# A change to a kernel

A Trainium2 kernel in raw Bass. Each change is traced through the code before it is run; then its result is given, and at the end why.

## The inputs

From the reference program:

~~~python
D_MODEL = 1024
BATCH = 1
SEQ = 256
DEPTH = 2
N_MIXERS = 4
D_FF = 2816
NORM_EPS = 1e-6
GN_EPS = 1e-5
ROPE_THETA = 10000.0
Q_BLOCK = 128
NEG_INF = -1e30
A_HEADS = 16
A_HEAD_DIM = 64
A_PATTERNS = ((128, 1), (512, 4), (2048, 16))
A_GROUPS = len(A_PATTERNS)
A_WIDTH = A_GROUPS * A_HEADS * A_HEAD_DIM
B_HEADS = 16
B_NOPE = 64
B_ROPE = 32
B_QK = B_NOPE + B_ROPE
B_VDIM = 64
B_Q_RANK = 384
B_KV_RANK = 256
C_HEADS = 8
C_KDIM = 128
C_VDIM = 256
C_CHUNK = 128
D_WIDTH = 1024
D_BLOCKS = 4
D_BLOCK = D_WIDTH // D_BLOCKS
D_CONV = 4
LRU_C = 8.0
f32 = jnp.float32
CTX_LEN = 256
GRID_W = 64
MLP_HIDDEN = 4 * D_MODEL
N_MOD = 6
NEG_INF_2 = -1e30
ATTN_HEADS = 16
ATTN_KV_HEADS = 4
ATTN_GROUP = ATTN_HEADS // ATTN_KV_HEADS
HEAD_DIM = D_MODEL // ATTN_HEADS
WINDOW = 128
ATTN_BLOCK = 128
ROPE_BASE = 10000.0
ROPE_AXIS_DIM = HEAD_DIM // 2
ROPE_FREQS = ROPE_AXIS_DIM // 2
GLA_HEADS = 4
GLA_KEY_DIM = D_MODEL // 2
GLA_VAL_DIM = D_MODEL
GLA_DK = GLA_KEY_DIM // GLA_HEADS
def setup_inputs(seed=0):
    out = dict(first_inputs(seed))
    for name, value in second_inputs(seed + 1).items():
        if name != "x":
            out[name + "_2"] = value
    return out
def setup_inputs(seed=0):
    import zlib
    import numpy as np
    out = dict(_drawn_inputs(seed))
    spreads = {}
    factors = {'a_q_gain': 5.801,
     'a_k_gain': 6.342,
     'b_q_a_gain': 6.968,
     'b_kv_a_gain': 3.906,
     'b_q_gain': 7.056,
     'b_k_gain': 6.516,
     'g_pre_mix_2': 5.454,
     'g_post_mix_2': 28.539,
     'g_pre_mlp_2': 23.847,
     'g_post_mlp_2': 31.843,
     'attn_sink_2': 8.0,
     'gla_gate_bias_2': 4.216,
     'gla_g_norm_2': 56.04}
    for name, (base, spread) in spreads.items():
        noise = np.random.default_rng([zlib.crc32(name.encode()), seed]).standard_normal(out[name].shape)
        drawn = base * np.exp(spread * noise) if base else spread * noise
        out[name] = jnp.asarray(drawn.astype(out[name].dtype))
    for name, factor in factors.items():
        out[name] = (out[name] * factor).astype(out[name].dtype)
    return out
~~~

## The kernel

This version passes the check below. Parts that the changes do not touch are left out, as marked.

~~~python
import math
import numpy as np
import concourse.bass as bass
import concourse.mybir as mybir
from concourse.alu_op_type import AluOpType as ALU
F32 = mybir.dt.float32
F32R = mybir.dt.float32r
I32 = mybir.dt.int32
ACT = mybir.ActivationFunctionType
AX = mybir.AxisListType.X
D = 1024
KT = 8
# ... lines 13 to 16 left out
NW = 3
# ... lines 18 to 49 left out
        at = MASK_B + (0 if tb == 0 else 128)
# ... lines 51 to 69 left out
    for at, half in ((0, 32), (32, 16)):
# ... lines 71 to 79 left out
        self.handle, self.step, self.n, self.at = handle, step, 0, {}
        self.fresh = set()
    def up(self, key):
        assert key not in self.fresh, key
        self.fresh.add(key)
        self.n += self.step
        self.at[key] = self.n
        return self.handle, self.step
    def name(self, key):
        self.at[key] = self.n
class Idle:
    def then_inc(self, handle, step):
        return self
# ... lines 93 to 99 left out
    def wait_ge(self, signal, key):
        if self.counting:
            return
        value = signal.at[key]
        if self.past.get(signal, 0) < value:
            self.past[signal] = value
            self.e.wait_ge(signal.handle, value)
# ... lines 107 to 113 left out
class Program:
# ... lines 115 to 120 left out
        self.lin, self.turned, self.summed, self.spread = s["lin"], s["turned"], s["summed"], s["spread"]
        self.scored, self.weighed, self.modded, self.gla_mm = s["scored"], s["weighed"], s["modded"], s["gla_mm"]
        self.hi, self.r_act, self.xh, self.hh, self.silu = s["hi"], s["r_act"], s["xh"], s["hh"], s["silu"]
        self.sq_act, self.root, self.evac, self.expd, self.a_step, self.y_act = s["sq_act"], s["root"], s["evac"], s["expd"], s["a_step"], s["y_act"]
        self.lo, self.r_dve, self.col, self.xl, self.mean = s["lo"], s["r_dve"], s["col"], s["xl"], s["mean"]
        self.diag, self.rstd_, self.gated_, self.prod, self.res = s["diag"], s["rstd"], s["gated"], s["prod"], s["res"]
        self.maxed, self.rotated, self.emptied, self.o_done = s["maxed"], s["rotated"], s["emptied"], s["o_done"]
        self.v_step, self.y_dve, self.mod = s["v_step"], s["y_dve"], s["mod"]
        self.ones, self.sq, self.powd, self.mul, self.hl = s["ones"], s["sq"], s["powd"], s["mul"], s["hl"]
# ... lines 130 to 148 left out
        at = (nc.sbuf_base + 63) // 64 * 64
# ... lines 150 to 162 left out
        self.XHB = sb("XH", [128, 4096], F32R, x_at)[:].rearrange("p (h k t) -> p h k t", h=2, k=KT)
        self.XLB = sb("XL", [128, 4096], F32R, x_at + 16384)[:].rearrange("p (h k t) -> p h k t", h=2, k=KT)
        self.XH = [self.XHB[:, h] for h in range(2)]
        self.XL = [self.XLB[:, h] for h in range(2)]
# ... lines 167 to 203 left out
        self.PS = nc.alloc_psum_tensor("PS", [128, 8, 512], F32)
        I = self.CST
# ... lines 206 to 240 left out
        self.gQ = v(H, 0, [128, 1024]).rearrange("p (h t) -> p h t", h=4)
        self.gK = v(H, 1024, [128, 2048]).rearrange("p (h t) -> p h t", h=4)
# ... lines 243 to 245 left out
        self.gD = v(H, 11264, [32, 512])
# ... lines 247 to 264 left out
        self.nXF = [v(H, 4096 + 2048 * i, [128, 2048]) for i in range(2)]
# ... lines 266 to 273 left out
        self.bank, self.bank_of = [[] for _ in range(8)], {}
        self.pe_mods = self.modulation_pe()
# ... lines 276 to 307 left out
        self.dve_mods = self.modulation_dve()
# ... lines 309 to 336 left out
        at = [c for c, (src, nk, nn, tag) in enumerate(self.stream) if tag == "grid"][0]
        gla = [c for c, (src, nk, nn, tag) in enumerate(self.stream) if tag == "gla"][0]
# ... lines 339 to 351 left out
    def pe_chunk(self, src, nk, nn, tag=""):
        c = len(self.stream)
        self.stream.append((src, nk, nn, tag))
        view = lambda t: t[:, 0:nk * nn].rearrange("p (k n) -> p k n", k=nk)
        if tag == "mod":
            return c, view(self.raw[c % NRAW]), None
        self.parted.append(c)
        return c, view(self.WH[(len(self.parted) - 1) % NW]), view(self.WL[c % NRAW])
# ... lines 360 to 364 left out
    def act_part(self):
        act, q = self.act, self.act_split
        j = self.parted[q]
        _, nk, nn, _ = self.stream[j]
        act.wait_ge(self.raws[j % NRAW], j)
        if q >= NW:
            act.wait_ge(self.lin, self.parted[q - NW])
        act.e.activation(self.WH[q % NW][:, 0:nk * nn], self.raw[j % NRAW][:, 0:nk * nn], ACT.Copy).then_inc(*self.hi.up(j))
        self.act_split += 1
    def dve_begin(self, n=1, held=0):
        for i in range(n):
            self.dve_begun += 1
            while self.dve_split < len(self.parted) and self.parted[self.dve_split] < self.dve_begun + AHEAD - (held if i + 1 == n else 0):
                self.dve_part()
    def dve_part(self):
        dve, q = self.dve, self.dve_split
        j = self.parted[q]
        _, nk, nn, _ = self.stream[j]
        dve.wait_ge(self.hi, j)
        wh = self.WH[q % NW][:, 0:nk * nn]
        dve.e.tensor_tensor(self.WL[j % NRAW][:, 0:nk * nn], self.raw[j % NRAW][:, 0:nk * nn], wh.bitcast(F32), ALU.subtract).then_inc(*self.lo.up(j))
        self.dve_split += 1
    def pe_bank(self, b):
        for signal, key in self.bank[b]:
            self.pe.wait_ge(signal, key)
    def empties(self, banks, *by):
        for b in banks:
# ... lines 392 to 402 stand in the diff
        return lambda kt: (self.XH[h][:, kt, :], self.XL[h][:, kt, :], [(self.xl, (tag, kt))])
    def x_both(self, tags):
        return lambda kt: (self.XHB[:, :, kt, :], self.XLB[:, :, kt, :], [(self.xl, (t, kt)) for t in tags])
    def hidden(self, T, tag):
        if T == 512:
            part = lambda t, kt: t[:, kt * T:kt * T + T].rearrange("p (h t) -> p h t", h=2)
# ... lines 409 to 413 left out
    def pe_linear(self, src, x, b0, T, name, tag="", mid=None):
        pe = self.pe
        K, nn = src.shape
        nb, nk_all = nn // 128, K // 128
        step = 4 if nn > 256 else 8
        for k0 in range(0, nk_all, step):
            nk = min(step, nk_all - k0)
            c, wh, wl = self.pe_chunk(src[k0 * 128:(k0 + nk) * 128, :], nk, nn, tag)
            for b in range(nb):
                out = self.PS[:, b0 + b, 0:T]
                if T == 512:
                    out = self.PS[:, b0 + b, :].rearrange("p (h t) -> p h t", h=2)
                for k in range(nk):
                    kt = k0 + k
                    xh, xl, ready = x(kt)
                    pe.wait_ge(self.lo, c)
                    for signal, key in ready:
                        pe.wait_ge(signal, key)
                    if kt == 0:
                        self.pe_bank(b0 + b)
                    o = slice(b * 128, b * 128 + 128)
                    m = self.mm3(out, (wh[:, k, o], wl[:, k, o]), (xh, xl), kt == 0, kt == nk_all - 1)
            m.then_inc(*self.lin.up(c))
            if mid and k0 + 2 * step >= nk_all and k0 + step < nk_all:
                mid()
        self.lin.name(name)
    def pe_tokens(self, src, tag, h, b, at, name, wtag=""):
        pe = self.pe
        K, nn = src.shape
        c, wh, wl = self.pe_chunk(src, K // 128, nn, wtag)
        for tb in range(2):
            xs = slice(tb * 128, tb * 128 + 128)
            for k in range(KT):
                pe.wait_ge(self.lo, c)
                pe.wait_ge(self.xl, (tag, k))
# ... lines 449 to 453 left out
    def pe_sums(self, tag, h, q, SQ, signal, key, b, folded):
        pe = self.pe
        ks = [4 * q] if folded else range(4 * q, 4 * q + 4)
        for k in ks:
            pe.wait_ge(signal, key)
            pe.wait_ge(self.ones, "ones")
            if q == 0:
                self.pe_bank(b)
            m = self.mm(self.PS[:, b, 0:256], self.ONES, SQ[:, k, :], k == 0, q == 1 and k == ks[-1])
        m.then_inc(*self.summed.up((tag, q)))
        self.empties([b], (self.root, tag))
    def pe_cols(self, tag, b, sq):
        pe = self.pe
        self.pe_bank(b)
        for tb in range(2):
            for q in range(2):
                at = 2048 + 1024 * q + 128 * tb
                pe.wait_ge(self.sq, (sq, q))
# ... lines 472 to 474 left out
    def pe_spread(self, tag, h, b):
        pe = self.pe
        dg = self.std[:, 256 * h:256 * h + 256]
        for tb in range(2):
# ... lines 479 to 482 left out
            self.mm(self.PS[:, b, 256 + 128 * tb:384 + 128 * tb], self.ONES, dg[:, o], True, True).then_inc(*self.spread.up((tag, tb)))
    def dve_mean(self, tag, h, ps, summed):
        dve, T = self.dve, self.TR[:, 4 * h:4 * h + 4]
        dve.wait_ge(self.summed, summed)
        dve.e.tensor_scalar(T[:, 2:4], ps, 1.0 / D, EPS, ALU.mult, ALU.add).then_inc(*self.mean.up(tag))
    def act_root(self, tag, h, b):
        act = self.act
        act.wait_ge(self.summed, (tag, 1))
        act.e.activation(self.rstd[:, 256 * h:256 * h + 256], self.PS[:, b, 0:256], ACT.Sqrt, scale=1.0 / D, bias=self.MH[:, 8:9]).then_inc(*self.root.up(tag))
# ... lines 492 to 495 left out
    def pool_pow(self, tag, h):
        pool, T = self.pool, self.TR[:, 4 * h:4 * h + 4]
        pool.wait_ge(self.mean, tag)
        pool.wait_ge(self.ones, "ones")
        pool.e.tensor_tensor(T[:, 0:2], T[:, 2:4], self.MH[:, 0:2], ALU.pow).then_inc(*self.powd.up(tag))
# ... lines 501 to 513 left out
    def tiles(self, t):
        return t.rearrange("p (k t) -> p k t", k=KT)
# ... lines 516 to 534 left out
    def feed_pool(self, tag, q, ready, free):
        pool, R = self.pool, self.R[:, 1]
        SQ = self.TMP[:, 2048 + 1024 * q:3072 + 1024 * q].rearrange("p (k t) -> p k t", k=4)
# ... lines 538 to 544 left out
    def res_dve(self, tag, half, factor):
        dve, b0 = self.dve, 4 * half
# ... lines 547 to 618 left out
        dve, at = self.dve, 0
# ... lines 620 to 635 left out
        act.e.activation(self.hs, self.ang_r, ACT.Sin, scale=0.5).then_inc(*self.a_step.up("half"))
# ... lines 637 to 653 left out
        up = lambda key: self.v_step.up(key)
# ... lines 655 to 673 left out
            dve.e.scalar_tensor_tensor(r, n, -c, r if i else a, ALU.mult, ALU.add).then_inc(*up(("rest", i)))
# ... lines 675 to 698 left out
    def swiglu_pe(self, s):
# ... lines 700 to 704 left out
        for g in range(6):
            nn = 512 if g < 5 else 256
            nb = nn // 128
# ... lines 708 to 719 left out
        for half in range(2):
            mid = None
            if context and half == 0:
                SQ = self.tiles(self.TMP[:, 2048:4096])
# ... lines 724 to 726 left out
    def sg(self, s, nb):
# ... lines 728 to 731 left out
    def swiglu_act(self, s):
        act, tag = self.act, f"f{s}"
        for g in range(6):
            nb = 4 if g < 5 else 2
            sg, hf = self.sg(g % 2, nb), self.hf(g % 2, nb)
# ... lines 737 to 748 left out
        nxt, slot, at = self.FEEDS[s]
# ... lines 750 to 762 left out
                act.e.activation(self.tiles(self.TMP[:, 2048:4096])[:, 4 * half:4 * half + 4, :], self.R[:, 1, 4 * half:4 * half + 4, :], ACT.Square).then_inc(*self.sq_act.up(("grid", half)))
                if half == 0:
                    self.prenorm_act("ctx0", 0, 0, 0, self.tiles(self.TMP[:, 0:2048]))
    def swiglu_dve(self, s):
        dve, tag, PS = self.dve, f"f{s}", self.PS
        three = lambda t: t.rearrange("p (b t) -> p b t", t=256)
        rs = self.rstd[:, 256:512].unsqueeze(1)
        for g in range(6):
            nb = 4 if g < 5 else 2
            sg, hf = self.sg(g % 2, nb), self.hf(g % 2, nb)
# ... lines 773 to 790 left out
        nxt, slot, at = self.FEEDS[s]
# ... lines 792 to 800 left out
    def swiglu_pool(self, s):
# ... lines 802 to 805 left out
        for g in range(6):
            nb = 4 if g < 5 else 2
            sg, hf = self.sg(g % 2, nb), self.hf(g % 2, nb)
# ... lines 809 to 818 left out
        SQ = self.tiles(self.TMP[:, 2048:4096])
# ... lines 820 to 838 left out
    def prenorm_act(self, tag, h, l, sub, XF, mid=None):
        act = self.act
        bias = self.MOD[:, l, 24 * sub:24 * sub + 8, 1 - h]
        for k in range(KT):
            act.wait_ge(self.v_step, ("prenorm", tag, k))
            act.e.activation(self.XH[h][:, k, :], XF[:, k, :], ACT.Identity, bias=bias[:, k:k + 1]).then_inc(*self.xh.up((tag, k)))
            if mid and k == 1:
                mid()
    def prenorm_dve(self, tag, h, l, sub, XF, free, mid=None):
        dve = self.dve
        gain, bias = self.MA[:, l, 2 * sub, :, 1 - h], self.MOD[:, l, 24 * sub:24 * sub + 8, 1 - h]
        rs = self.rstd[:, 256 * h:256 * h + 256]
        dve.wait_ge(self.rstd_, tag)
        dve.wait_ge(self.mod, (l, 24 * sub // 4 + 3))
        for signal, key in free:
            dve.wait_ge(signal, key)
        for k in range(KT + 2):
            if k < KT:
                dve.e.scalar_tensor_tensor(XF[:, k, :], self.R[:, h, k, :], gain[:, k:k + 1], rs, ALU.mult, ALU.mult).then_inc(*self.v_step.up(("prenorm", tag, k)))
            if k >= 2:
                j = k - 2
                dve.wait_ge(self.xh, (tag, j))
                dve.e.scalar_tensor_tensor(self.XL[h][:, j, :], XF[:, j, :], bias[:, j:j + 1], self.XH[h][:, j, :].bitcast(F32), ALU.add, ALU.subtract).then_inc(*self.xl.up((tag, j)))
            if mid and k == 5:
                mid()
    def modulation_pe(self):
        pe, PS = self.pe, self.PS
# ... lines 866 to 873 left out
        before = None
        for l in range(2):
            w = self.A["w_mod_2"][l]
            for n in range(12):
                for k0 in (0, 4):
                    c, wr, _ = self.pe_chunk(w[k0 * 128:k0 * 128 + 512, n * 512:n * 512 + 512], 4, 512, "mod")
# ... lines 880 to 908 left out
    def fill_act(self, b):
        self.act_settle()
        self.act_mods.send(b)
# ... lines 912 to 929 left out
        before = None
# ... lines 931 to 940 left out
    def turn_o_pe(self, tag, O, ready, h):
        pe = self.pe
        for k2 in range(4):
            pe.wait_ge(*ready)
            self.pe_bank(k2)
            for k in range(2):
                for tb in range(2):
                    kt = 2 * k2 + k
# ... lines 949 to 998 left out
        at = (768 if tb else 1024) * j
# ... lines 1000 to 1002 left out
    def dilated_pe(self):
        pe, PS = self.pe, self.PS
        w_in, w_out = self.A["a_w_in"][0], self.A["a_w_out"][0]
# ... lines 1006 to 1123 left out
    def dilated_act(self):
        act, PS = self.act, self.PS
        nm, den, sq = self.small[:, 34:36], self.small[:, 40:48], self.aT[0]
# ... lines 1127 to 1151 left out
        def score(hs, s):
            hd, tb, _ = self.dil_step(s)
# ... lines 1154 to 1198 left out
        dve, PS = self.dve, self.PS
# ... lines 1200 to 1280 left out
    def dilated_pool(self):
        pool = self.pool
        ss, rs = self.small[:, 16:24], self.small[:, 24:32]
        XR, QR = [self.TMP[:, 512 * i:512 * i + 512] for i in range(2)], [self.TMP[:, 1024 + 512 * i:1536 + 512 * i] for i in range(2)]
# ... lines 1285 to 1287 left out
        emptied = None
        self.tokens_pow("dil")
        for hs in range(4):
            for i in range(9):
# ... lines 1292 to 1301 left out
                emptied = ("dil", kind, hs, g)
# ... lines 1303 to 1322 left out
    def latent_pe(self):
        pe, PS = self.pe, self.PS
        w_in, w_qu, w_kvu, w_out = (self.A[n][0] for n in ("b_w_in", "b_w_q_up", "b_w_kv_up", "b_w_out"))
# ... lines 1326 to 1335 left out
        for _ in range(FILL_LATENTS):
# ... lines 1337 to 1345 left out
        def up(src, kt0, nk, nn, b0, name):
            c, wh, wl = self.pe_chunk(src, nk, nn)
            for tb in range(2):
                xs = slice(tb * 128, tb * 128 + 128)
                for k in range(nk):
                    pe.wait_ge(self.lo, c)
                    pe.wait_ge(self.xl, ("latc", kt0 + k))
                    if k == 0:
                        self.pe_bank(b0 + tb)
                    m = self.mm3(PS[:, b0 + tb, 0:nn], (self.bCH[:, kt0 + k, xs], self.bCL[:, kt0 + k, xs]), (wh[:, k, :], wl[:, k, :]), k == 0, k == nk - 1)
            m.then_inc(*self.lin.up(c))
            self.lin.name(name)
# ... lines 1358 to 1435 left out
    def latent_act(self):
        act, PS, sm, CQ = self.act, self.PS, self.small, self.bCQ
# ... lines 1438 to 1440 left out
        SQ = [self.bT[0], self.bT3]
# ... lines 1442 to 1451 left out
        before = (self.evac, ("lat", "in", 2))
# ... lines 1453 to 1461 left out
        for _ in range(FILL_LATENTS):
# ... lines 1463 to 1530 left out
    def latent_dve(self):
        dve, PS, sm, CQ = self.dve, self.PS, self.small, self.bCQ
# ... lines 1533 to 1537 left out
        SQ, XR = [self.bT[0], self.bT3], [four(self.bT[1]), four(self.TMP[:, 2048:2816])]
# ... lines 1539 to 1549 left out
        for _ in range(FILL_LATENTS):
# ... lines 1551 to 1606 left out
        def turn_p(hs, hd):
# ... lines 1608 to 1611 left out
            dve.e.tensor_copy(self.bPT[hd % 2], PS[:, b, 0:384]).then_inc(*self.emptied.up(("lat", "p", hs, hd)))
# ... lines 1613 to 1660 left out
    def latent_pool(self):
# ... lines 1662 to 1665 left out
        XR = [four(self.bT[1]), four(self.TMP[:, 2048:2816])]
# ... lines 1667 to 1672 left out
        pool.wait_ge(self.sq_act, ("lat", "c", 1, 1))
        for i, d in enumerate((384, 256)):
            rstd(ss[:, 2 * i:2 * i + 2], rs[:, 2 * i:2 * i + 2], 2, d, ("c", i))
        def head_norm(w, hs):
            pool.wait_ge(self.v_step, ("lat", "sums", hs) if w else ("lat", "sum", 0, hs))
            if hs:
                pool.wait_ge(self.emptied, ("lat", ("q", "k")[w], hs - 1))
            rstd(ss8[w], rs8[w], 8, 96, (w, hs))
        def rotate(w, hs):
# ... lines 1682 to 1692 left out
            pool.wait_ge(self.emptied, ("lat", ("q", "k")[w], hs))
# ... lines 1694 to 1702 left out
    def pe_halves(self, src, tags, out, hooks, name, tag=""):
        pe = self.pe
        blocks = [self.pe_chunk(src[512 * i:512 * i + 512, :], 4, 512, tag) for i in range(2)]
        for h in (1, 0):
            for kt in range(KT):
                c, wh, wl = blocks[kt // 4]
                for b in range(4):
                    bank, at = out(h, b)
                    pe.wait_ge(self.lo, c)
                    pe.wait_ge(self.xl, (tags[h], kt))
# ... lines 1713 to 1723 stand in the diff
    def y_made(self, first, key):
        return (self.y_act if first else self.y_dve), key
    def to_y_act(self, key, half, h, p, lin, first, last, free=()):
        act = self.act
        y, SQ = self.y_of(half, h)
        for signal, k in free:
            act.wait_ge(signal, k)
        if first:
            act.wait_ge(self.lin, lin)
            if last:
                act.e.activation(SQ, p, ACT.Square).then_inc(*self.sq_act.up(key))
            act.e.activation(y, p, ACT.Copy).then_inc(*self.y_act.up(key))
        elif last:
            act.wait_ge(self.y_dve, key)
            act.e.activation(SQ, y, ACT.Square).then_inc(*self.sq_act.up(key))
    def to_y_dve(self, key, half, h, p, lin, before):
        dve = self.dve
        y, _ = self.y_of(half, h)
# ... lines 1742 to 1744 left out
    def y_fold_pool(self, key, h):
        self.pool.wait_ge(self.sq_act, key)
        self.pool_fold(self.y_of(0, h)[1], key)
    def gated_dve(self, tag, h, q, l, sub, rms, y):
# ... lines 1749 to 1753 left out
        dve.wait_ge(self.mod, (l, 6 * sub + 5))
# ... lines 1755 to 1760 left out
    def last_products_pe(self, t, src, xs, tags, first):
        YSQ = [self.tiles(self.TMP[:, 2048 * h:2048 * h + 2048]) for h in range(2)]
        SQ = self.tiles(self.nSQ[0])
        self.pe_linear(src[:, 0:512], xs, 0, 512, (t, "o", 0))
        self.empties(range(4), self.y_made(first, (t, 0, 0)))
        def hooks():
            yield
# ... lines 1768 to 1774 stand in the diff
            self.pe_sums(t + "y1", 1, 1, YSQ[1], self.sq_act, (t, 1, 1), 0, False)
            yield
            yield
        self.pe_halves_of(src[:, 512:1024], xs, tags, lambda h, b: ((4 if h else 6) + b // 2, 256 * (b % 2)), hooks(), (t, "o", 1))
# ... lines 1779 to 1791 stand in the diff
        next(hooks, None)
        for h in (1, 0):
            for b in range(4):
                bank, at = out(h, b)
                for kt in range(KT):
                    c, wh, wl = blocks[kt // 4]
                    xh, xl, ready = xs(kt)
                    pe.wait_ge(self.lo, c)
# ... lines 1800 to 1816 left out
    def last_products_act(self, t, first, l, sub, free):
        self.act_begin(2)
        for h in (1, 0):
            self.to_y_act((t, 0, h), 0, h, self.y_banks(0, h), (t, "o", 0), first, True, free)
        self.act_begin(2, 1)
        self.to_y_act((t, 1, 1), 1, 1, self.y_banks(1, 1), ((t, "o", 1), 1), first, True)
        self.act_root(t + "y1", 1, 0)
        self.act_part()
        self.squares_act(t + "n1", 1, self.tiles(self.TMP[:, 2048:4096]), [[(self.res, (t, 1, q))] for q in range(2)])
# ... lines 1826 to 1834 stand in the diff
    def rest_act(self, t, l, sub):
        self.squares_act(t + "n0", 0, self.tiles(self.nSQ[0]), [[(self.res, (t, 0, q))] for q in range(2)])
        self.act_root(t + "n0", 0, 6)
        self.prenorm_act(t + "n0", 0, *self.next_norm(l, sub), self.tiles(self.nXF[0]))
    def last_products_dve(self, t, first, l, sub, before):
        PS = self.PS
        self.dve_begin(2)
        if not first:
            for h in (1, 0):
                self.to_y_dve((t, 0, h), 0, h, self.y_banks(0, h), (t, "o", 0), before(0, h))
        self.dve_begin(2, 1)
        if not first:
            self.to_y_dve((t, 1, 1), 1, 1, self.y_banks(1, 1), ((t, "o", 1), 1), before(1, 1))
        self.dve_invert(t + "y1", 1)
        for q in range(2):
            self.gated_dve(t, 1, q, l, sub, t + "y1", self.y_made(first, (t, q, 1)))
        self.dve_part()
        if not first:
# ... lines 1853 to 1864 stand in the diff
        for h in (1, 0):
            self.y_fold_pool((t, 0, h), h)
    def last_product_pe(self, t, src, xs, first, nxt):
        SQ = self.tiles(self.TMP[:, 2048:4096])
        for half in range(2):
            early = (lambda: self.pe_sums(t + "y1", 1, 0, SQ, self.sq, (t, 0, 1), 0, True)) if half else None
            self.pe_linear(src[:, half * 512:half * 512 + 512], xs, 4 * half, 256, (t, "o", half), mid=early)
# ... lines 1872 to 1876 left out
                self.pe_sums(t + "n1", 1, q, self.tiles(self.nSQ[1]), self.sq_act, (t + "n1", q), 4, False)
# ... lines 1878 to 1884 left out
            self.squares_act(t + "n1", 1, self.tiles(self.nSQ[1]), [[(self.res, (t, 1, q))] for q in range(2)])
# ... lines 1886 to 1888 left out
            self.prenorm_act(t + "n1", 1, *self.next_norm(l, sub), self.tiles(self.nXF[1]))
    def last_product_dve(self, t, first, l, sub, n_chunks, nxt, before):
        PS = self.PS
# ... lines 1892 to 1901 left out
            self.prenorm_dve(t + "n1", 1, *self.next_norm(l, sub), self.tiles(self.nXF[1]), [(self.lin, (t, "o", 1))])
    def last_product_pool(self, t, nxt):
        self.y_fold_pool((t, 0, 1), 1)
    def mlp_pe(self, l):
        w_in, w_out = self.A["w_mlp_in_2"][l], self.A["w_mlp_out_2"][l]
        T = 256 if l else 512
        per, nb = 4096 // T, 1024 // T
        xs = self.x_of("glan1", 1) if l else self.x_both(("gridn1", "gridn0"))
        for grp in range(32 // per):
            for i in range(per // 4):
                b0 = 4 * (i % 2)
# ... lines 1913 to 1919 stand in the diff
                    self.empties(range(b0 + j, b0 + j + nb), (self.evac, ("mlp", l, grp, (4 * i + j) // nb)))
            src = w_out[grp * per * 128:(grp + 1) * per * 128, :]
            H = self.hidden(T, lambda kt: ("mlp", l, grp, kt // nb))
            if (grp + 1) * per == 32:
                if l == 0:
                    self.rest_mlp = self.last_products_pe("mlp0", src, H, None, False)
                else:
                    self.last_product_pe("mlp1", src, H, False, False)
                break
# ... lines 1929 to 1934 stand in the diff
        per, nb = 4096 // T, 1024 // T
        HH = self.HH if l else self.mHH
        u = 0
        for grp in range(32 // per):
            for i in range(per // 4):
                b0 = 4 * (i % 2)
# ... lines 1941 to 1946 stand in the diff
                    sg, hf = self.sg(s, 4), self.hf(s, 4)
                    act.wait_ge(self.lin, ("mlp", l, grp, "in", i))
                    if u > 2:
                        act.wait_ge(self.mul, self.mlp_key(l, u - 3))
                    elif u == 1:
                        act.wait_ge(self.summed, ("glan1", 1) if l else ("gridn0", 1))
                    act.e.activation(sg.rearrange("p (b t) -> p b t", b=nb), self.PS[:, b0 + j:b0 + j + nb, 0:T], ACT.Relu).then_inc(*self.evac.up(("mlp", l, grp, v)))
                    act.wait_ge(self.mul, ("mlp", l, grp, v))
                    if i + j == 0:
                        act.wait_ge(self.lin, ("mlp", l, grp - 1, "out", 1)) if grp else act.wait_ge(self.xl, ("glan1", 7) if l else ("gridn0", 7))
                    act.e.activation(HH[:, v * 1024:v * 1024 + 1024], hf, ACT.Copy).then_inc(*self.hh.up(("mlp", l, grp, v)))
            if (grp + 1) * per == 32:
                free = [(self.hl, ("mlp", l, grp, 3))]
                if l == 0:
                    self.last_products_act("mlp0", False, 0, 1, free)
# ... lines 1962 to 1964 left out
            for half in range(2):
                self.act_begin(per // 4)
                if grp == 0:
                    for i, h in ((1, 1), (0, 0)) if l == 0 else ((0, 1),):
                        self.to_y_act(("mlp", l, grp, half, h), half, h, self.PS[:, 4 * half:4 * half + 4, 256 * i:256 * i + 256], ("mlp", l, grp, "out", half), True, False)
    def mlp_key(self, l, u):
        return ("mlp", l, u // 4, u % 4)
    def mlp_dve(self, l):
        per = 16 if l else 8
        for grp in range(32 // per):
# ... lines 1975 to 1980 stand in the diff
            if (grp + 1) * per == 32:
                if l == 0:
                    self.last_products_dve("mlp0", False, 0, 1, before)
                else:
                    self.last_product_dve("mlp1", False, 1, 1, 4, False, before)
# ... lines 1986 to 1991 left out
    def mlp_pool(self, l):
        pool = self.pool
        T = 256 if l else 512
        per, nb = 4096 // T, 1024 // T
        HH, HL = (self.HH, self.HL) if l else (self.mHH, self.mHL)
        u = 0
        for grp in range(32 // per):
            for v in range(4):
                s = u % 2
                u += 1
                sg, hf = self.sg(s, 4), self.hf(s, 4)
# ... lines 2003 to 2007 left out
                pool.e.tensor_tensor(hf, sg, sg, ALU.mult).then_inc(*self.mul.up(key))
# ... lines 2009 to 2016 left out
    def grid_sp(self):
        self.sp.wait_ge(self.xl, ("dilo", 6))
# ... lines 2019 to 2021 left out
    def grid_pe(self):
        pe, PS, TMP = self.pe, self.PS, self.TMP
# ... lines 2024 to 2027 left out
        def proj(n, b0):
            c, wh, wl = self.pe_chunk(w_qkv[:, 256 * n:256 * n + 256], 8, 256, "grid")
            for tb in range(4):
                h, o = tb // 2, tb % 2
                xs = slice(o * 128, o * 128 + 128)
                for k in range(KT):
                    pe.wait_ge(self.lo, c)
                    pe.wait_ge(self.xl, (tags[h], k))
# ... lines 2036 to 2046 left out
        SQ = self.tiles(TMP[:, 2048:4096])
# ... lines 2048 to 2130 left out
        for _ in queries(0):
# ... lines 2132 to 2147 left out
        self.rest_grid = self.last_products_pe("grid", w_o, self.x_both(("go0", "go1")), None, True)
    def grid_act(self):
        act, PS, TMP = self.act, self.PS, self.TMP
# ... lines 2151 to 2157 left out
        self.prenorm_act("grid", 1, 0, 0, self.tiles(TMP[:, 0:2048]))
# ... lines 2159 to 2220 left out
        for _ in queries(0):
# ... lines 2222 to 2248 left out
    def grid_dve(self):
        dve, PS = self.dve, self.PS
# ... lines 2251 to 2254 left out
        dve.e.tensor_scalar(sk8, self.small[:, 232:248], 8.0, None, ALU.mult).then_inc(*self.v_step.up(("grid", "sink")))
        self.dve_begin()
        self.dve_invert("grid", 1)
        self.prenorm_dve("grid", 1, 0, 0, self.tiles(self.TMP[:, 0:2048]), [(self.res, ("f3", 1))])
        for g in range(4):
            dve.wait_ge(self.turned, ("grid", "k", g))
            dve.e.tensor_copy(self.cKT[:, g, :], PS[:, 4 + g % 2, :]).then_inc(*self.emptied.up(("grid", "k", g)))
# ... lines 2262 to 2271 left out
                dve.e.tensor_tensor_reduce(self.cSM[u][:, 0:n], PS[:, b, 0:n], self.CST[:, 512 * o:512 * o + n], 1.0, sk8[:, 4 * g + hd:4 * g + hd + 1], ALU.add, ALU.max, mx[seg][:, c:c + 1]).then_inc(*self.maxed.up(("grid", g, i)))
            dve.wait_ge(self.maxed, ("grid", g, i0 + 1))
            dve.e.tensor_scalar(nm[seg][:, c - 1:c + 1], mx[seg][:, c - 1:c + 1], -0.125, None, ALU.mult).then_inc(*self.v_step.up(("grid", "neg", g, i0)))
# ... lines 2275 to 2278 left out
                dve.e.tensor_tensor(e8.rearrange("p (o h) -> p o h", o=2), nm[seg].rearrange("p (o h) -> p o h", o=2), sinks, ALU.add).then_inc(*self.v_step.up(("grid", "sinks", g, seg)))
        def turn_p(g, i):
# ... lines 2281 to 2286 left out
            dve.e.tensor_copy(self.cPT[1][:, 0:n * 128], PS[:, self.bank_of["grid", "p", g, i], 0:n * 128]).then_inc(*self.emptied.up(("grid", "p", g, i)))
        def recips(g, seg):
            dve.wait_ge(self.expd, ("grid", "sinks", g, seg))
            dve.e.tensor_tensor(dens[seg], dens[seg], e8, ALU.add).then_inc(*self.v_step.up(("grid", "sum", g, seg)))
# ... lines 2291 to 2298 left out
            dve.e.tensor_tensor(O, O, PS[:, self.bank_of["grid", "r", g, seg], :].rearrange("p (k t) -> p k t", k=2), ALU.mult).then_inc(*self.o_done.up(("grid", g, seg)))
# ... lines 2300 to 2344 left out
                pool.e.tensor_tensor(x[:, b], x[:, b], C[:, b].unsqueeze(1).to_broadcast([128, 4, 64]), ALU.mult).then_inc(*self.p_step.up(("grid", "cos", n, b)))
# ... lines 2346 to 2350 left out
    def gla_sp(self):
        sp, A = self.sp, self.A
        wd = self.gWD.rearrange("p (k e r) -> p k e r", e=2, k=KT)
        sp.wait_ge(self.xl, ("go1", 6))
# ... lines 2355 to 2357 left out
        for d in range(2):
            sp.e.dma_start(wd[:, :, d, :], A["gla_w_gate_down_2"][0, d].rearrange("(k p) r -> p k r", p=128)).then_inc(*self.ld_gate.up(("down", d)))
        sp.wait_ge(self.p_step, ("gla", "up"))
        for d in range(2):
            sp.e.dma_start(self.gUP[16 * d:16 * d + 16, d, :], A["gla_w_gate_up_2"][0, d]).then_inc(*self.ld_gate.up(("up", d)))
        sp.e.dma_start(self.gnr, A["gla_g_norm_2"][0].partition_broadcast(128)).then_inc(*self.ld_gate.up("gate"))
    def gla_pe(self):
        pe, PS = self.pe, self.PS
# ... lines 2366 to 2383 stand in the diff
                pe.wait_ge(self.lo, c)
                for tb in tbs:
                    h, xs = tb // 2, slice(tb % 2 * 128, tb % 2 * 128 + 128)
                    for k in range(4):
                        kt = k0 + k
                        if kt == 0:
# ... lines 2390 to 2393 left out
        def gates(h):
            for z in range(2):
                d = z
                pe.wait_ge(self.emptied, ("gla", "down"))
                pe.wait_ge(self.ld_gate, "gate")
                self.pe_bank(z)
                self.mm(PS[:, z, :], self.gUP[:, d, h * 128:h * 128 + 128], self.gD, True, True).then_inc(*self.gla_mm.up(("gates", h, d)))
# ... lines 2401 to 2405 left out
        def out_gate(h):
            c, wh, wl = self.pe_chunk(w[:, 2048 + 256 * h:2304 + 256 * h], 8, 256, "gla")
            for tb in range(2):
                xs = slice(tb * 128, tb * 128 + 128)
                for k in range(KT):
                    pe.wait_ge(self.lo, c)
# ... lines 2412 to 2428 left out
        def chunks(h, d, fill):
# ... lines 2430 to 2434 left out
            for tb in range(2):
                o = slice(tb * 128, tb * 128 + 128)
                self.mm(PS[:, b, o], self.gki[d][:, o], gqd[:, o], True, True).then_inc(*self.scored.up(("gla", h, d, tb)))
# ... lines 2438 to 2456 left out
        def result(h):
            for tb in range(2):
# ... lines 2459 to 2462 left out
                for d in range(2):
                    pe.wait_ge(self.emptied, ("gla", "at", h, d))
# ... lines 2465 to 2499 left out
    def gla_x(self, h):
        i = min(h, 1)
        return self.gA[i], self.gN[i], self.gB[i], self.gX[i]
    def gla_act(self):
        act, PS = self.act, self.PS
# ... lines 2505 to 2519 stand in the diff
                z = d
                bias = self.COL[:, 213 + 4 * d + h:214 + 4 * d + h]
                act.wait_ge(self.gla_mm, ("gates", h, d))
                if h > 1:
                    for e in range(2):
# ... lines 2525 to 2530 left out
            act.e.activation(a, a, ACT.Exp, scale=-1.0).then_inc(*self.a_step.up(("gla", "exp", h)))
# ... lines 2532 to 2535 left out
            for d in range(2):
# ... lines 2537 to 2540 left out
                act.e.activation(self.gla_dec(h, d), tot, ACT.Exp, scale=1 / 16).then_inc(*self.a_step.up(("gla", "dec", h, d)))
# ... lines 2542 to 2544 left out
            for d in range(2):
# ... lines 2546 to 2550 left out
                act.e.activation(xs[d], xs[d], ACT.Exp, scale=1 / 16).then_inc(*self.a_step.up(("gla", "ke", h, d)))
                act.e.activation(a[:, d, 0:256], B[d][:, 256:512], ACT.Exp, scale=1 / 16).then_inc(*self.a_step.up(("gla", "qd", h, d)))
                act.e.activation(a[:, d, 256:512], B[d][:, 256:512], ACT.Exp, scale=-1 / 16).then_inc(*self.a_step.up(("gla", "ki", h, d)))
            yield
        values = lambda n: act.e.activation(self.gV[:, :, 512 * n:512 * n + 512], PS[:, 4 * n:4 * n + 4, :], ACT.Copy).then_inc(*self.evac.up(("gla", "v", n)))
# ... lines 2556 to 2569 left out
        def turn_keys(h, d):
# ... lines 2571 to 2573 left out
            act.e.activation(self.gKE[d].rearrange("p b d -> p (b d)"), PS[:, 2 + d, :], ACT.Copy).then_inc(*self.evac.up(("gla", "ke", h, d)))
        def result(h):
            junk = self.std[:, 0:256]
            for tb in range(2):
                act.wait_ge(self.weighed, ("gla", h))
                if h or tb:
                    act.wait_ge(self.sq_act, ("gla head", h, 0) if tb else ("gla head", h - 1, 1))
                if h:
                    act.wait_ge(self.norm, ("gla", h - 1, tb))
                act.e.activation(junk, PS[:, 6, 256 * tb:256 * tb + 256], ACT.Square, accum_out=ss[:, tb:tb + 1]).then_inc(*self.sq_act.up(("gla head", h, tb)))
# ... lines 2584 to 2603 left out
    def gla_dve(self):
        dve, PS = self.dve, self.PS
        lat = lambda v: v[:, 256:512].rearrange("p (c t) -> p c t", t=64)
        rs = self.small[:, 178:180]
        TRI = self.TRI.rearrange("p (e t) -> p e t", e=2)
        self.rest_dve("mlp0", False, 0, 1)
        dve.wait_ge(self.a_step, ("gla", "down"))
# ... lines 2611 to 2617 stand in the diff
            for d in range(2):
                z = d
                bias = self.COL[:, 213 + 4 * d + h:214 + 4 * d + h]
                dve.wait_ge(self.a_step, ("gla", "abs", h, d))
                dve.e.tensor_scalar(g[:, d, :], PS[:, z, :], bias, 0.0, ALU.add, ALU.min).then_inc(*self.v_step.up(("gla", "least", h, d)))
            yield
# ... lines 2624 to 2641 left out
            for d in range(2):
# ... lines 2643 to 2646 left out
                dve.e.tensor_tensor(self.gki[d], self.gK[:, h, 256:512], a[:, d, 256:512], ALU.mult).then_inc(*self.v_step.up(("gla", "ki", h, d)))
# ... lines 2648 to 2657 left out
        def chunks(h, d, ahead):
# ... lines 2659 to 2666 left out
            t.then_inc(*self.emptied.up(("gla", "at", h, d)))
# ... lines 2668 to 2680 left out
        def result(h):
            dve.wait_ge(self.sq_act, ("gla head", h, 1))
# ... lines 2683 to 2799 left out
~~~

## The check

Each version is built for the chip and then run in the instruction-level simulator with its race detector on. The run must end, and the outputs must be finite and agree with the reference within bounds. A version can fail by a data race, a semaphore race, a deadlock, NaN or inf, wrong values, a read of memory that it has not written, or a refusal by the build. The simulator fills memory that was never written with NaN and refuses most reads of bytes that still belong to an earlier tile.

## Change 1, to the kernel above

~~~diff
--- before.py
+++ after.py
@@ -392,11 +392,11 @@
             self.bank[b] = by
     def mm(self, out, l, r, start, stop, skip=False):
         return self.pe.e.matmul(out, l, r, start=start, stop=stop, skip_group_check=skip)
-    def mm3(self, out, l, r, start, stop):
+    def mm3(self, out, l, r, start, stop, skip=False):
         (lh, ll), (rh, rl) = l, r
-        self.mm(out, lh, rh, start, False)
-        self.mm(out, lh, rl, False, False)
-        return self.mm(out, ll, rh, False, stop)
+        self.mm(out, lh, rh, start, False, skip)
+        self.mm(out, lh, rl, False, False, skip)
+        return self.mm(out, ll, rh, False, stop, skip)
     def tr(self, out, i, n=128):
         return self.pe.e.transpose(out, i, self.ident if n == 128 else self.CST[0:n, IDENT:IDENT + n])
     def x_of(self, tag, h):
@@ -1713,11 +1713,14 @@
                     if kt == 0:
                         self.pe_bank(bank)
                     o = slice(b * 128, b * 128 + 128)
-                    m = self.mm3(self.PS[:, bank, at:at + 256], (wh[:, kt % 4, o], wl[:, kt % 4, o]), (self.XH[h][:, kt, :], self.XL[h][:, kt, :]), kt == 0, kt == KT - 1)
+                    m = self.mm3(self.PS[:, bank, at:at + 256], (wh[:, kt % 4, o], wl[:, kt % 4, o]), (self.XH[h][:, kt, :], self.XL[h][:, kt, :]), kt == 0, kt == KT - 1, True)
+                if kt == 3:
+                    if h == 0:
+                        m.then_inc(*self.lin.up(c))
+                    next(hooks, None)
             m.then_inc(*self.lin.up((name, h)))
             next(hooks, None)
-        for c, _, _ in blocks:
-            self.lin.name(c)
+        self.lin.name(c)
         self.lin.name(name)
     def y_of(self, half, h):
         return self.Y[:, h, 4 * half:4 * half + 4, :], self.tiles(self.TMP[:, 2048 * h:2048 * h + 2048])[:, 4 * half:4 * half + 4, :]
@@ -1768,7 +1771,6 @@
             yield
             self.pe_sums(t + "y1", 1, 0, YSQ[1], self.sq, (t, 0, 1), 0, True)
             yield
-            self.pe_sums(t + "y0", 0, 0, YSQ[0], self.sq, (t, 0, 0), 2, True)
             yield
             self.empties([4, 5], self.y_made(first, (t, 1, 1)))
             yield
@@ -1779,13 +1781,16 @@
         self.empties([6, 7], self.y_made(first, (t, 1, 0)))
         for q in range(2):
             self.pe_sums(t + "n1", 1, q, YSQ[1], self.sq_act, (t + "n1", q), 4, False)
-        self.pe_mods.send((1, 6))
-        self.pe_sums(t + "y0", 0, 1, YSQ[0], self.sq_act, (t, 1, 0), 2, False)
-        def rest():
+        self.pe_sums(t + "y0", 0, 0, YSQ[0], self.sq, (t, 0, 0), 5, True)
+        self.pe_sums(t + "y0", 0, 1, YSQ[0], self.sq_act, (t, 1, 0), 5, False)
+        self.pe_mods.send((4, 7))
+        def rest(wait):
+            for _ in range(wait):
+                yield
             for q in range(2):
                 self.pe_sums(t + "n0", 0, q, SQ, self.sq_act, (t + "n0", q), 6, False)
             yield
-        return rest()
+        return rest
     def pe_halves_of(self, src, xs, tags, out, hooks, name):
         pe = self.pe
         blocks = [self.pe_chunk(src[512 * i:512 * i + 512, :], 4, 512) for i in range(2)]
@@ -1826,9 +1831,9 @@
         self.act_part()
         self.act_root(t + "n1", 1, 4)
         self.to_y_act((t, 1, 0), 1, 0, self.y_banks(1, 0), ((t, "o", 1), 0), first, True)
-        self.fill_act(1)
+        self.fill_act(4)
         self.act.wait_ge(self.lin, ((t, "o", 1), 0))
-        self.prenorm_act(t + "n1", 1, *self.next_norm(l, sub), self.tiles(self.nXF[1]), lambda: self.act_root(t + "y0", 0, 2))
+        self.prenorm_act(t + "n1", 1, *self.next_norm(l, sub), self.tiles(self.nXF[1]), lambda: self.act_root(t + "y0", 0, 5))
         self.act_settle()
     def next_norm(self, l, sub):
         return (l, 1) if sub == 0 else (l + 1, 0)
@@ -1853,12 +1858,14 @@
             self.to_y_dve((t, 1, 0), 1, 0, self.y_banks(1, 0), ((t, "o", 1), 0), before(1, 0))
         self.dve_part()
         self.dve_invert(t + "n1", 1)
-        self.prenorm_dve(t + "n1", 1, *self.next_norm(l, sub), self.tiles(self.nXF[1]), [(self.lin, ((t, "o", 1), 0))], lambda: self.dve_mods.send(6))
+        self.prenorm_dve(t + "n1", 1, *self.next_norm(l, sub), self.tiles(self.nXF[1]), [(self.lin, ((t, "o", 1), 0))], lambda: self.dve_mods.send(7))
     def rest_dve(self, t, first, l, sub):
+        self.dve_begin(2, 1)
         self.dve_invert(t + "y0", 0)
         for q in range(2):
             self.gated_dve(t, 0, q, l, sub, t + "y0", self.y_made(first, (t, q, 0)))
-        self.dve_begin(2, 1)
+        if not first:
+            self.dve_part()
         self.dve_invert(t + "n0", 0)
         self.prenorm_dve(t + "n0", 0, *self.next_norm(l, sub), self.tiles(self.nXF[0]), [])
     def last_products_pool(self, t):
@@ -1913,7 +1920,13 @@
                 c0 = (grp * per + 4 * i) * 128
                 name = ("mlp", l, grp, "in", i)
                 if l == 0 and grp + i == 0:
-                    self.pe_halves(w_in[:, c0:c0 + 512], {1: "gridn1", 0: "gridn0"}, lambda h, b: (b, 256 * h), self.rest_grid, name)
+                    self.mlp_first(w_in, name)
+                    for b in range(4):
+                        self.empties([b], (self.evac, ("mlp", 0, 0, b // nb)))
+                        self.empties([4 + b], (self.evac, ("mlp", 0, 0, (4 + b) // nb)))
+                    continue
+                elif l == 0 and grp == 0 and i == 1:
+                    continue
                 else:
                     self.pe_linear(w_in[:, c0:c0 + 512], xs, b0, T, name)
                 for j in range(0, 4, nb):
@@ -1929,6 +1942,37 @@
             for half in range(2):
                 self.pe_linear(src[:, half * 512:half * 512 + 512], H, 4 * half, T, ("mlp", l, grp, "out", half))
                 self.empties(range(4 * half, 4 * half + 4), self.y_made(grp == 0, ("mlp", l, grp, half, 1 if l else 0)))
+    def mlp_first(self, w_in, name):
+        pe = self.pe
+        tags, hooks = {1: "gridn1", 0: "gridn0"}, self.rest_grid(0)
+        chunks = [self.pe_chunk(w_in[512 * (i % 2):512 * (i % 2) + 512, 512 * (i // 2):512 * (i // 2) + 512], 4, 512) for i in range(4)]
+        for h in (1, 0):
+            for i in range(3):
+                c, wh, wl = chunks[i]
+                for k in range(4):
+                    kt = 4 * (i % 2) + k
+                    for b in range(4):
+                        bank = 4 * (i // 2) + b
+                        pe.wait_ge(self.lo, c)
+                        pe.wait_ge(self.xl, (tags[h], kt))
+                        if kt == 0:
+                            self.pe_bank(bank)
+                        o = slice(b * 128, b * 128 + 128)
+                        m = self.mm3(self.PS[:, bank, 256 * h:256 * h + 256], (wh[:, k, o], wl[:, k, o]), (self.XH[h][:, kt, :], self.XL[h][:, kt, :]), kt == 0, kt == KT - 1, True)
+                if h == 0:
+                    m.then_inc(*self.lin.up(c))
+                    if i == 1:
+                        self.lin.name(name)
+            if h == 1:
+                next(hooks)
+        c, wh, wl = chunks[3]
+        for b in range(4):
+            for k in range(4):
+                pe.wait_ge(self.lo, c)
+                o = slice(b * 128, b * 128 + 128)
+                m = self.mm3(self.PS[:, 4 + b, :].rearrange("p (h t) -> p h t", h=2), (wh[:, k, o], wl[:, k, o]), (self.XHB[:, :, 4 + k, :], self.XLB[:, :, 4 + k, :]), False, k == 3, True)
+        m.then_inc(*self.lin.up(c))
+        self.lin.name(name[:-1] + (1,))
     def mlp_act(self, l):
         act = self.act
         T = 256 if l else 512
@@ -1941,6 +1985,7 @@
                 self.act_begin(2, 1 if l == 0 and grp + i == 0 else 0)
                 if l == 0 and grp + i == 0:
                     self.rest_act("grid", 0, 0)
+                    self.act_part()
                 for j in range(0, 4, nb):
                     s, v = u % 2, (4 * i + j) // nb
                     u += 1
@@ -1975,6 +2020,7 @@
             for i in range(per // 4):
                 if l == 0 and grp + i == 0:
                     self.rest_dve("grid", True, 0, 0)
+                    self.dve_part()
                 else:
                     self.dve_begin(2)
             before = lambda half, h: self.y_made(grp == 1, ("mlp", l, grp - 1, half, h))
@@ -2366,18 +2412,18 @@
         w, w_o = self.A["gla_w_in_2"][0], self.A["gla_w_o_2"][0]
         tags = {1: "mlp0n1", 0: "mlp0n0"}
         TRI = self.TRI
-        self.pe_halves(w[:, 512:1024], tags, lambda h, b: (b, 256 * h), self.rest_mlp, ("gla", "k"), "gla")
-        self.empties(range(4), (self.evac, ("gla", "k")))
+        self.pe_linear(w[:, 0:512], self.x_of("mlp0n1", 1), 0, 256, ("gla", "q"), "gla")
+        self.empties(range(4), (self.evac, ("gla", "q")))
+        self.pe_halves(w[:, 512:1024], tags, lambda h, b: (4 + b, 256 * h), self.rest_mlp(0), ("gla", "k"), "gla")
+        self.empties(range(4, 8), (self.evac, ("gla", "k")))
         pe.wait_ge(self.v_step, ("gla", "down"))
-        self.pe_bank(7)
+        self.pe_bank(3)
         for k in range(KT):
             xh, xl, _ = self.x_both(("mlp0n1", "mlp0n0"))(k)
             lhs = [t[:, k].rearrange("p e r -> p (e r)") for t in (self.GDH, self.GDL)]
-            m = self.mm3(PS[0:32, 7, :].rearrange("p (h t) -> p h t", h=2), lhs, (xh, xl), k == 0, k == KT - 1)
+            m = self.mm3(PS[0:32, 3, :].rearrange("p (h t) -> p h t", h=2), lhs, (xh, xl), k == 0, k == KT - 1)
         m.then_inc(*self.gla_mm.up("down"))
-        self.empties([7], (self.emptied, ("gla", "down")))
-        self.pe_linear(w[:, 0:512], self.x_of("mlp0n1", 1), 4, 256, ("gla", "q"), "gla")
-        self.empties(range(4, 8), (self.evac, ("gla", "q")))
+        self.empties([3], (self.emptied, ("gla", "down")))
         def by_tokens(c0, b0, tbs, name):
             for k0 in (0, 4):
                 c, wh, wl = self.pe_chunk(w[k0 * 128:k0 * 128 + 512, c0:c0 + 512], 4, 512, "gla")
@@ -2505,15 +2551,17 @@
         lat = lambda v: v[:, 256:512].rearrange("p (c t) -> p c t", t=64)
         ss = self.small[:, 176:178]
         self.act_begin(2, 1)
+        self.act_part()
         self.rest_act("mlp0", 0, 1)
+        act.wait_ge(self.lin, ("gla", "q"))
+        act.wait_ge(self.xl, ("mlp0n0", 7))
+        act.e.activation(self.gQ, PS[:, 0:4, 0:256], ACT.Copy, scale=128 ** -0.5).then_inc(*self.evac.up(("gla", "q")))
         act.wait_ge(self.xl, ("mlp0n0", 7))
         act.wait_ge(self.ld_gate, "gate")
         act.e.activation(self.GDH, self.gWD.rearrange("p (k e r) -> p k e r", e=2, k=KT), ACT.Copy).then_inc(*self.a_step.up(("gla", "down")))
         act.wait_ge(self.lin, ("gla", "k"))
-        act.e.activation(self.gK, PS[:, 0:4, :], ACT.Copy).then_inc(*self.evac.up(("gla", "k")))
+        act.e.activation(self.gK, PS[:, 4:8, :], ACT.Copy).then_inc(*self.evac.up(("gla", "k")))
         self.act_begin(2)
-        act.wait_ge(self.lin, ("gla", "q"))
-        act.e.activation(self.gQ, PS[:, 4:8, 0:256], ACT.Copy, scale=128 ** -0.5).then_inc(*self.evac.up(("gla", "q")))
         def gates(h):
             a, g, b, X = self.gla_x(h)
             for d in range(2):
@@ -2611,7 +2659,7 @@
         dve.e.tensor_tensor(self.GDL, self.gWD.rearrange("p (k e r) -> p k e r", e=2, k=KT), self.GDH.bitcast(F32), ALU.subtract).then_inc(*self.v_step.up(("gla", "down")))
         self.dve_begin()
         dve.wait_ge(self.gla_mm, "down")
-        dve.e.tensor_copy(self.gD, PS[0:32, 7, :]).then_inc(*self.emptied.up(("gla", "down")))
+        dve.e.tensor_copy(self.gD, PS[0:32, 3, :]).then_inc(*self.emptied.up(("gla", "down")))
         self.dve_begin()
         def gates(h):
             a, g, b, X = self.gla_x(h)
~~~

### Trace

1. The hunks, in order.
 - `mm3` gains `skip`, passed to `skip_group_check`.
 - `pe_halves`: matmuls skip the group check. At `kt == 3` block 0's `lin` is raised for h = 0 and a hook runs on both halves. Only the last block is then named.
 - `last_products_pe`: the y0 sums move from bank 2 to bank 5, mods use `(4, 7)`, and `rest` becomes a callable.
 - ACT and DVE sides: `fill_act(4)`, the root of y0 from bank 5, `dve_mods.send(7)`, and `dve_begin` moved forward in `rest_dve`.
 - `mlp_pe`: the first two groups go to the new `mlp_first`, banks 0-7.
 - `mlp_act`, `mlp_dve`: one extra part each.
 - `gla_*`: q first in banks 0-3, k in banks 4-7, gate-down in bank 3.

2. `mm3` and `skip`. The flag silences a check and leaves `start` and `stop` unchanged. The wrong bits, if any, must be found by hand.

3. y0 sums in bank 5. Is bank 5 free? `self.empties([4, 5], self.y_made(first, (t, 1, 1)))` precedes the sums, and `pe_sums` calls `self.pe_bank(b)` at q = 0. ACT reads `self.act_root(t + "y0", 0, 5)` after `summed (y0, 1)`. Writer and reader name the same bank. YSQ[0] is TMP[0:2048], while `squares_act` for n1 writes TMP[2048:4096]. The later q = 0 sum reads bytes that n1's squares do not replace. This closes.

4. Mods at banks 4 and 7. PE sends `(4, 7)`, ACT fills 4, DVE sends 7. Bank 4 had n1's sums, with `empties([b], (self.root, tag))` behind them, and ACT issues `act_root(t + "n1", 1, 4)` before `fill_act(4)`. Bank 7 waits for `y_made (t,1,0)` if the modulation generator calls `pe_bank`; its body is left out.

5. Chunk supply in `mlp_first`. Call its chunks c0..c3. With NW = 3, c3 reuses the WH slot of c0, so ACT's split of c3 waits for `lin` of c0.
 - PE raises c0 at h = 0, i = 0, which needs `xl (gridn0, kt)`.
 - ACT issues `rest_act` first and `act_part()` after it, so the n0 normalisation is not behind the c3 split.
 - DVE does `rest_dve`, then `dve_part()`.
 - PE waits for `lo` of c3 only after all of h = 0.
 No cycle shows. AHEAD and NRAW are left out, but `held = 1` plus one later part matches this order.

6. Hooks. `rest(0)` runs no waiting yields, performs both n0 sums and yields once. `next(hooks)` in `mlp_first` is called once, at h = 1. In the gla call, the first hook runs at kt = 3 of h = 1, and later calls default to None. No StopIteration escapes.

7. Names. `name` is `("mlp", 0, 0, "in", 0)`, so `name[:-1] + (1,)` is `("mlp", 0, 0, "in", 1)`, the key that `mlp_act` awaits for i = 1. Key i = 0 is named after c1's raise at h = 0, and ACT then reads banks 0-3 complete. This closes.

8. PSUM bits in `mlp_first`, banks 0-3. Trip h = 1, i = 0, kt = 0, b = 0: `start` into bank 0, columns 256:512. kt 1..7 accumulate through i = 1. Then h = 0, kt = 0 starts columns 0:256. By the Trainium skill's PSUM page the start clears the written bits of the whole 2 KiB bank on the written quadrants, but leaves data. Columns 256:512 are already final and receive no further matmul. Banks 0-3 are right.

9. Banks 4-7. `for i in range(3)` gives i = 2 only kt 0..3.
 - h = 1, i = 2, kt = 0, b = 0: bank 4, columns 256:512, `start=True`; kt 1..3 add. The partial is P1 over K rows 0..511.
 - h = 0, i = 2, kt = 0, b = 0: bank 4, columns 0:256, `start=True` again. This clears the bits of columns 256:512 while P1 is unfinished. kt 1..3 set only bits of columns 0:256.
 - Chunk 3: `self.mm3(self.PS[:, 4 + b, :]..., False, k == 3, True)` covers both halves without start. At k = 0, first product, columns 0:256 have set bits and add. Columns 256:512 have clear bits and are overwritten.
 Does anything restore P1? No matmul sets those bits in between, and no other line reads P1. So the h = 1 tokens of hidden features 512..1023 keep only K rows 512..1023. The same holds for banks 5, 6 and 7. The chip raises no error for this, and `skip` is True on these matmuls.

10. Bank 6 in the same routine. At h = 1 after i = 2, the hook puts the n0 sums in bank 6, columns 0:256, with start. That clears P1's bits one step earlier. The wait `self.pe_bank(bank)` at h = 0, kt = 0 lets ACT's root finish before columns 0:256 are reused, so no conflict arises here.

11. gla k in `pe_halves`: banks 4 + b, columns 256h. For h = 1, kt 0..3 write bank 6 (b = 2), columns 256:512. The hook at kt = 3 calls `pe_sums(t + "n0", 0, q, SQ, ..., 6, False)`, whose start clears bank 6. Then kt = 4, b = 2 continues with start False, finds clear bits and overwrites. One 128-feature key block for h = 1 tokens loses half its contraction.

12. Ordering at that place. ACT's `act_root(t + "n0", 0, 6)` reads bank 6, columns 0:256 after `summed`. PE goes on to kt = 4..7, b = 2 in bank 6, with `pe_bank` only at `kt == 0`. The `lo` wait for the second k block is met by `dve_part()` ahead of `dve_invert(n0)`, so it does not wait for the root. A PE write and an ACT read of one bank and quadrant are therefore unordered. The PSUM page calls this a collision even at disjoint columns. The bytes themselves do not overlap, so it counts only if the detector works by bank.

13. gla q and gate-down. gQ is evacuated from banks 0-3 after `lin (gla, q)`. `pe_bank(3)` waits for that evacuation before gate-down, and DVE reads `PS[0:32, 3, :]` after `gla_mm "down"`. The ACT split of the fourth chunk waits for `lin` of the first q chunk, which needs only mlp0n1. This closes.

14. Size of the error. Step 9 removes half of the contraction for 512 of 4096 hidden features for every h = 1 token before Relu and squaring. Step 11 damages key features too. The h = 1 tokens feed the last layer (`self.x_of("glan1", 1)`), and everything stays finite.

15. Ranking. The lost partial sums of steps 9 and 11 are certain on every schedule. The bank conflict of step 12 is unordered, but on disjoint columns, and may be reported instead. No deadlock shows. The forecast is a run that ends with finite, wrong values, with the bank conflict as the main alternative.

Verdict before the run: it gives wrong values (chance of passing: 9 in 100).

### Result

The version failed with a data race.

~~~text
PsumBankConflict: PSUM bank conflict (core 0): Activation READ(PS) and the earlier PE WRITE(PS) both use PSUM bank 6, partitions 0-31, and nothing orders them: the earlier instruction is PE instruction #13167 and engine Activation is only synchronized with PE instructions through #13148.
Prior Instruction I-14473 :  PE Matmult out=[dt.float32@PS_set+3328:[[4096, 128], [1, 256]]] in=[dt.float32r@XH_50_set+3328:[[4096, 128], [1, 256]], dt.float32r@WH2_60_set+768:[[2048, 128], [1, 128]]] start_tensor_calc=False stop_tensor_calc=False tile_size=(128, 128) tile_position=(0, 0) 
Current Instruction I-18912 : ACT Activation wait:S[summed]>=26 out=[dt.float32@rstd_71_set:[[512, 128], [1, 256]]] in=[dt.float32@PS_set+3072:[[4096, 128], [1, 256]], dt.float32@MH_76_set+8:[[16, 128], [1, 1]], 0.0009765625, 0] func=ActivationFunctionType.Sqrt  update:S[root]++1
~~~

## Trying a fix

Step 12: PS+3328 is bank 6, column 256, in `("gla", "k")`, h = 1, kt = 5, b = 2; the ACT read at PS+3072 is the n0 root, synchronized only through PE #13148, before #13167. Sums need a bank without an open group; steps 9 to 11 are cured alongside.

~~~diff
--- before.py
+++ after.py
@@ -1789,5 +1789,5 @@
                 yield
             for q in range(2):
-                self.pe_sums(t + "n0", 0, q, SQ, self.sq_act, (t + "n0", q), 6, False)
+                self.pe_sums(t + "n0", 0, q, SQ, self.sq_act, (t + "n0", q), 2 if t == "grid" else 6, False)
             yield
         return rest
@@ -1840,5 +1840,5 @@
     def rest_act(self, t, l, sub):
         self.squares_act(t + "n0", 0, self.tiles(self.nSQ[0]), [[(self.res, (t, 0, q))] for q in range(2)])
-        self.act_root(t + "n0", 0, 6)
+        self.act_root(t + "n0", 0, 2 if t == "grid" else 6)
         self.prenorm_act(t + "n0", 0, *self.next_norm(l, sub), self.tiles(self.nXF[0]))
     def last_products_dve(self, t, first, l, sub, before):
@@ -1959,5 +1959,5 @@
                             self.pe_bank(bank)
                         o = slice(b * 128, b * 128 + 128)
-                        m = self.mm3(self.PS[:, bank, 256 * h:256 * h + 256], (wh[:, k, o], wl[:, k, o]), (self.XH[h][:, kt, :], self.XL[h][:, kt, :]), kt == 0, kt == KT - 1, True)
+                        m = self.mm3(self.PS[:, bank, 256 * h:256 * h + 256], (wh[:, k, o], wl[:, k, o]), (self.XH[h][:, kt, :], self.XL[h][:, kt, :]), kt == 0 and (h == 1 or i < 2), kt == KT - 1, True)
                 if h == 0:
                     m.then_inc(*self.lin.up(c))
@@ -2415,5 +2415,5 @@
         self.pe_linear(w[:, 0:512], self.x_of("mlp0n1", 1), 0, 256, ("gla", "q"), "gla")
         self.empties(range(4), (self.evac, ("gla", "q")))
-        self.pe_halves(w[:, 512:1024], tags, lambda h, b: (4 + b, 256 * h), self.rest_mlp(0), ("gla", "k"), "gla")
+        self.pe_halves(w[:, 512:1024], tags, lambda h, b: (4 + b, 256 * h), self.rest_mlp(1), ("gla", "k"), "gla")
         self.empties(range(4, 8), (self.evac, ("gla", "k")))
         pe.wait_ge(self.v_step, ("gla", "down"))
~~~

`rest_mlp(1)` delays the sums until h = 1 is complete, and `pe_bank(6)` then orders h = 0 behind the root. Grid sums use bank 2, whose h = 1 group is finished. In banks 4-7 the h = 0 half overwrites clear bits without a second `start`, so P1 survives. The sums now also need the second k block, which `dve_part()` supplies before `dve_invert(n0)`, so no cycle appears. Left-out lines may still hide a later fault. Chance of passing: 80 in 100.

The patched version passed the check.

The pass confirms that bank 6 is no longer shared unordered and that the outputs agree; no hunk was tested alone, and the patched version was not run on a chip. It is a cure: `rest_mlp(1)` puts the key product's h = 1 writes before the sums, and `pe_bank(6)` puts its h = 0 writes behind the root. The move of the grid sums to bank 2 and the `start` left off in banks 4-7 play no part in the reported conflict; they keep P1. Given up is the key product's kt = 3 hook placement for those sums, ahead of kt = 4..7. That `dve_part()` supplies the second k block rests on the left-out `AHEAD`.

## Why change 1 failed

The rule is on the Trainium skill's PSUM page: two engines may not use one bank and quadrant at once, even at disjoint columns, and the detector asks for an order between them. Before the change, keys stood in banks 0-3 and these sums in bank 6, after the whole h = 1 half. On a chip, overlapping accesses would, by that page, raise a collision error and mostly give wrong read data (not run).

The trace in hindsight. Step 12 found the exact pair but left it open: "it counts only if the detector works by bank". The check names data races without saying whether its detector works by bank, but the page cited in that step makes the bank and quadrant the unit. That was reason enough to expect a report before the run.

Step 15 then ranked by certainty of damage and passed over when each fault is noticed. Lost partial sums stay finite and show when outputs are compared, after the run. The detector stops the run at an unordered pair, and step 12 had found no ordering line, so that fault was no less certain.

Steps 9 and 11 stand by the skill's rule on written bits, though no run shows their values. The patched version has neither loss: the h = 0 half in banks 4-7 does not start again, and the key half is complete before the sums enter bank 6. Step 10 was right on both counts: the sums cleared P1's bits there too, and the n0 root was ordered by `pe_bank`. The patched version sends those sums to bank 2.

To carry over. When a change lets two engines use one PSUM bank and quadrant, find the line that orders each pair of their accesses, whichever columns they use. A `start` there also needs every other accumulation group in that bank and quadrant to be complete. Of two faults equally certain, rank the one the detector stops on ahead of the one seen only when outputs are compared.
